# A change to a kernel

A Trainium2 kernel in Tile. Each change is traced through the code before it is run; then its result is given, and at the end why.

## The inputs

From the reference program:

~~~python
D_MODEL = 1024
BATCH = 1
SEQ = 256
DEPTH = 1
N_META = 16
EPS = 1e-6
BLOCK = 128
D_RNN = D_MODEL
RG_BLOCKS = 8
RG_BS = D_RNN // RG_BLOCKS
CONV_W = 4
RG_C = 8.0
MLA_HEADS = 16
Q_LORA = 384
KV_LORA = 256
QK_NOPE = 64
QK_ROPE = 32
V_DIM = 64
ROPE_BASE = 10000.0
PEER_HEADS = 8
PEER_NKEYS = 128
PEER_EXPERTS = PEER_NKEYS * PEER_NKEYS
PEER_QDIM = 256
PEER_TOPK = 16
IN_SIZES = (D_RNN, D_RNN, Q_LORA, KV_LORA, QK_ROPE, D_MODEL, D_MODEL)
IN_SPLITS = tuple(int(s) for s in np.cumsum(IN_SIZES)[:-1])
D_IN = int(sum(IN_SIZES))
DEPTH_2 = 2
N_A_LAYERS = DEPTH_2 // 2
N_B_LAYERS = DEPTH_2 - N_A_LAYERS
HEAD_DIM = 64
SB_HEADS = D_MODEL // HEAD_DIM
SWA_Q_HEADS = D_MODEL // HEAD_DIM
SWA_KV_HEADS = 4
SWA_GROUP = SWA_Q_HEADS // SWA_KV_HEADS
WINDOW = 128
Q_BLOCK = 128
D_FF = 2816
ROPE_THETA = 10000.0
RMS_EPS = 1e-6
FFN_RES_SCALE = 0.5
_drawn_inputs = setup_inputs
def setup_inputs(seed=0):
    out = dict(first_inputs(seed))
    for name, value in second_inputs(seed + 1).items():
        if name != "x":
            out[name + "_2"] = value
    return out
def setup_inputs(seed=0):
    import zlib
    import numpy as np
    out = dict(_drawn_inputs(seed))
    spreads = {}
    factors = {'norm1_g': 3.878,
     'rg_ba': 8.0,
     'rg_bx': 7.241,
     'q_norm_g': 7.607,
     'kv_norm_g': 7.747,
     'final_g': 4.714,
     'ffn1_norm_2': 4.788,
     'mix_norm_2': 3.901,
     'ffn2_norm_2': 5.967,
     'kv_norm_2': 8.0,
     'swa_sinks_2': 53.056,
     'final_norm_2': 8.289}
    for name, (base, spread) in spreads.items():
        noise = np.random.default_rng([zlib.crc32(name.encode()), seed]).standard_normal(out[name].shape)
        drawn = base * np.exp(spread * noise) if base else spread * noise
        out[name] = __import__('jax').numpy.asarray(drawn.astype(out[name].dtype))
    for name, factor in factors.items():
        out[name] = (out[name] * factor).astype(out[name].dtype)
    return out
~~~

## The kernel

This version passes the check below. Parts that the changes do not touch are left out, as marked.

~~~python
from contextlib import ExitStack
import numpy as np
import concourse.bass as bass
import concourse.tile as tile
from concourse import mybir
F32 = mybir.dt.float32
F32R = mybir.dt.float32r
U32 = mybir.dt.uint32
AF = mybir.ActivationFunctionType
OP = mybir.AluOpType
AX = mybir.AxisListType
PSUM = bass.MemoryType.PSUM
D = 1024
KB = 8
NM = 16
S = 256
T = NM + S
EPS = 1e-6
NEG = -1e30
HEADS = 16
FF = 2816
NF = FF // 128
EXP_BLOCKS = 128
NU1 = 66
NU2 = 62
PACE = 1.7
QB = 6
BURST = 1.4
NBURST = 14
NG = S // 4
PV = {}
# ... lines 32 to 37 left out
NPV = _off
CST = {}
_off = 0
for _n, _w in (("ident", 128), ("ones", 128), ("iota", 128), ("half", 2)):
    CST[_n] = (_off, _w)
    _off += _w
NCST = _off
# ... lines 45 to 53 left out
    C2[_n] = (_off, _w)
    _off += _w
NC2 = _off
SHIFT = {'norm2': 192, 'f10': 32, 'mix0': 32, 'f20': 224, 'kvn2': 32, 'f11': 208, 'mix1': 32, 'f21': 80}
class Pool:
    def __init__(self, pool, unit=64):
        self.pool, self.unit = pool, unit
    def tile(self, shape, dt, shift=None, **kw):
        n, o = int(np.prod(shape[1:])), (shift or 0) // 4
        m = -(-(n if shift is None else n + 60) // self.unit) * self.unit
        if m == n:
            return self.pool.tile(list(shape), dt, **kw)
        t = self.pool.tile([shape[0], m], dt, **kw)[:, o:o + n]
        names = "abcde"[:len(shape) - 1]
        sizes = dict(zip(names, shape[1:]))
        return t if len(names) == 1 else t.rearrange(f"p ({' '.join(names)}) -> p {' '.join(names)}", **sizes)
def sbuf(ctx, tc, name, bufs, unit=64):
    return Pool(ctx.enter_context(tc.tile_pool(name=name, bufs=bufs)), unit)
class Slots:
    def __init__(self):
        self.all, self.occ, self.clock = [], {}, 0
    def add(self, ap, until=1 << 30):
        self.all.append([ap, until, self.clock])
    def take(self, j):
        free = [s for s in self.all if j < s[1] and not any(o is s for o in self.occ.values())]
        if not free:
            return None
        s = min(free, key=lambda s: (s[1], s[2]))
        self.occ[j] = s
        return s[0]
    def free(self, j):
        self.clock += 1
        self.occ.pop(j)[2] = self.clock
class Norm:
    def __init__(self, net, pool, h, scale, junk, outs, final=None):
        self.net, self.pool, self.h, self.scale, self.junk = net, pool, h, scale, junk
        self.outs, self.final = outs, final
        self.x = final[0] if final else net.halves(h)
        self.ss = pool.tile([128, 4], F32, name="ss")
        self.s2 = pool.tile([128, 4], F32, name="s2") if final else None
        self.p = None
    def take(self, i, acc):
        nc, tb = self.net.nc, i // 2
# ... lines 97 to 101 left out
        else:
            nc.vector.scalar_tensor_tensor(self.h[:, tb, s], acc, self.scale, self.h[:, tb, s], op0=OP.mult, op1=OP.add)
        if self.final:
            nc.vector.tensor_mul(out=self.x[i], in0=self.h[:, tb, s], in1=self.final[1][i % 2])
        if i < 3:
            self.square(i)
    def square(self, i):
        act = self.net.nc.scalar.activation
        s = slice((i % 2) * 512, (i % 2) * 512 + 512)
        act(self.junk[i], self.h[:, i // 2, s], AF.Square, scale=1.0 / 32, accum_out=self.ss[:, i:i + 1])
        if self.final:
            act(self.junk[i], self.x[i], AF.Square, scale=1.0 / 32, accum_out=self.s2[:, i:i + 1])
    def trans(self, i):
        net, (tb, hf) = self.net, divmod(i, 2)
        if self.p is None:
            bk = [net.ps.tile([128, 512], F32, name="b", tag="b") for _ in range(4)]
            self.p = [bk[k // 2][:, (k % 2) * S:(k % 2 + 1) * S] for k in range(KB)]
        for j in range(4):
            net.nc.tensor.transpose(self.p[4 * hf + j][:, tb * 128:tb * 128 + 128], self.x[i][:, j * 128:j * 128 + 128],
                                    net.ident)
    def finish(self):
        net = self.net
        (hi, lo), gain = self.outs[0]
        for hf in range(2):
            if hf:
                self.trans(3)
                self.square(3)
            for k in range(4 * hf, 4 * hf + 4):
                net.split(hi[:, k, :], lo[:, k, :], self.p[k], gain[:, k:k + 1])
    def more(self):
        for (hi, lo), gain in self.outs[1:]:
            for k in range(KB):
                self.net.split(hi[:, k, :], lo[:, k, :], self.p[k], gain[:, k:k + 1])
    def factor(self):
        net, nc, half = self.net, self.net.nc, self.net.c("half")[:, 0:1]
        self.r = r = self.pool.tile([128, 8], F32, name="r")
        for tb in range(2):
            q, t, r12 = (r[:, 2 * i + tb:2 * i + tb + 1] for i in (0, 1, 3))
            a, b = slice(2 * tb, 2 * tb + 1), slice(2 * tb + 1, 2 * tb + 2)
            if self.final:
                nc.gpsimd.tensor_scalar(q, self.ss[:, a], self.ss[:, b], EPS, op0=OP.add, op1=OP.add)
                nc.gpsimd.tensor_add(out=t, in0=self.s2[:, a], in1=self.s2[:, b])
                nc.gpsimd.tensor_scalar(t, q, EPS, t, op0=OP.mult, op1=OP.add)
                nc.gpsimd.tensor_tensor(out=r12, in0=t, in1=half, op=OP.pow)
            else:
                net.rstd(r12, self.ss[:, a], self.ss[:, b])
        return r[:, 6:8]
    def spread(self, pool):
        net = self.net
        p = net.bank(S)
        for tb in range(2):
            d = net.diag(pool, self.r[:, 6 + tb:7 + tb], tb)
            net.nc.tensor.matmul(p[:, tb * 128:tb * 128 + 128], net.ones, d, start=True, stop=True)
        self.rb = pool.tile([128, S], F32, name="rb", bufs=1)
        net.nc.scalar.activation(self.rb, p, AF.Copy)
        return self.rb
class Net:
    def __init__(self, ctx, tc, A):
        self.tc, self.nc, self.A = tc, tc.nc, A
        self.base = sbuf(ctx, tc, "base", 1)
        self.ps = ctx.enter_context(tc.tile_pool(name="ps", bufs=4, space=PSUM))
        self.plan, self.di, self.si, self.li, self.ci = [], 0, 0, 0, 0
        self.raw, self.hi, self.lo = {}, {}, {}
        self.rs, self.hs, self.ls = Slots(), Slots(), Slots()
        self.places(self.base, 2, 4, 4)
        self.RA, self.SA, self.done = 6, 3, 0
        self.b2 = 1 << 30
        self.cst = self.base.tile([128, NCST], F32, name="cst")
        self.pv = self.base.tile([128, NPV], F32, name="pv")
        self.ident = self.c("ident")
        self.ones = self.c("ones")
    def places(self, pool, nr, nh, nl, until=1 << 30):
        for n, k, sl in (("raw", nr, self.rs), ("whi", nh, self.hs), ("wlo", nl, self.ls)):
            for i in range(k):
                dt = F32 if n == "raw" else F32R
                sl.add(pool.tile([128, 1024], dt, name=f"{n}{i}", bufs=1), until)
    def c(self, n):
        o, w = CST[n]
        return self.cst[:, o:o + w]
    def g(self, n, k=None):
        o, w = PV[n]
        return self.pv[:, o:o + w] if k is None else self.pv[:, o + k:o + k + 1]
# ... lines 184 to 205 left out
    def prefetch(self, i):
        nc = self.nc
        while self.di < min(i + self.RA, len(self.plan)):
            j = self.di
            t = self.rs.take(j)
            if t is None:
                break
            self.raw[j] = t
            nc.sync.dma_start(out=t, in_=self.plan[j])
            self.di += 1
    def losplits(self, n):
        while self.li <= n and self.li < self.si:
            j = self.li
            t = self.ls.take(j)
            if t is None:
                assert j > self.ci
                break
            self.lo[j] = t
            self.nc.vector.tensor_sub(out=t, in0=self.raw.pop(j), in1=self.hi[j].bitcast(F32))
            self.rs.free(j)
            self.li += 1
    def chunk(self):
        i = self.ci
        self.pump(i)
        self.ci += 1
        return self.hi.pop(i), self.lo.pop(i)
    def chunks(self, n):
        i = self.ci
        self.pump(i, 5)
        self.losplits(i + n - 1)
        self.ci += n
        return [(self.hi.pop(j), self.lo.pop(j)) for j in range(i, i + n)]
    def lin_b(self, ps, w, c0, xT, nk, n0, n1):
        self.lin_bs([(ps, w)], c0, xT, nk, n0, n1)
    def lin_bs(self, pairs, c0, xT, nk, n0, n1, ks=None):
        mm = self.nc.tensor.matmul
        xhi, xlo = xT
        for k in ks or range(nk):
            s = slice(c0 + k * 128, c0 + (k + 1) * 128)
            for ps, (whi, wlo) in pairs:
                mm(ps, whi[:, s], xhi[:, k, n0:n1], start=(k == 0), stop=False)
                mm(ps, whi[:, s], xlo[:, k, n0:n1], start=False, stop=False)
                mm(ps, wlo[:, s], xhi[:, k, n0:n1], start=False, stop=(k == nk - 1))
    def row_a(self, acc, w, xT, k, first, last):
        mm = self.nc.tensor.matmul
        whi, wlo = w
        xhi, xlo = xT
        for tb in range(2):
            t = slice(tb * 128, (tb + 1) * 128)
            for h in range(2):
                mm(acc[tb * 2 + h], xhi[:, k, t], whi[:, h * 512:(h + 1) * 512], start=first, stop=False)
            for h in range(2):
                mm(acc[tb * 2 + h], xhi[:, k, t], wlo[:, h * 512:(h + 1) * 512], start=False, stop=False)
            for h in range(2):
                mm(acc[tb * 2 + h], xlo[:, k, t], whi[:, h * 512:(h + 1) * 512], start=False, stop=last)
    def accs(self, n):
        return [self.ps.tile([128, 512], F32, name="acc", tag="acc")[:, :S] for _ in range(n)]
    def acc4(self):
        return [self.ps.tile([128, 512], F32, name="acc", tag="acc") for _ in range(4)]
    def bank(self, n=512, p=128):
        t = self.ps.tile([128, 512], F32, name="b", tag="b")
        return t[:p, :n]
    def split(self, hi, lo, src, scale=None):
        nc = self.nc
        if scale is None:
            nc.scalar.activation(hi, src, AF.Copy)
            nc.vector.tensor_sub(out=lo, in0=src, in1=hi.bitcast(F32))
        else:
            nc.scalar.activation(hi, src, AF.Identity, scale=scale)
            nc.vector.scalar_tensor_tensor(lo, src, scale, hi.bitcast(F32), op0=OP.mult, op1=OP.subtract)
    def tail(self, acc, rows, norm=None):
        mm = self.nc.tensor.matmul
        n = len(rows)
        for i in range(4):
            t = slice((i // 2) * 128, (i // 2) * 128 + 128)
            c = slice((i % 2) * 512, (i % 2) * 512 + 512)
            for j, ((whi, wlo), (xhi, xlo), k) in enumerate(rows):
                mm(acc[i], xhi[:, k, t], whi[:, c], start=False, stop=False)
                mm(acc[i], xhi[:, k, t], wlo[:, c], start=False, stop=False)
                mm(acc[i], xlo[:, k, t], whi[:, c], start=False, stop=j == n - 1)
            if norm:
                norm.take(i, acc[i])
        if norm:
            norm.finish()
    def rstd(self, r, a, b, p=128):
        nc = self.nc
        nc.gpsimd.tensor_scalar(r, a, b, EPS, op0=OP.add, op1=OP.add)
        nc.gpsimd.tensor_tensor(out=r, in0=r, in1=self.c("half")[:p, 0:1], op=OP.pow)
    def diag(self, pool, r, tb):
        d = pool.tile([128, 128], F32, name=f"dg{tb}", bufs=1)
        self.nc.vector.tensor_scalar(d, self.ident, r, None, op0=OP.mult)
        return d
    def residual(self, pool, h, acc, scale, final=None, ahead=False):
# ... lines 299 to 301 left out
        ss = pool.tile([128, 4], F32, name="ss")
        s2 = pool.tile([128, 4], F32, name="s2")
        r = pool.tile([128, 8], F32, name="r")
        dg = []
        for tb in range(2):
# ... lines 307 to 334 left out
    def to_T(self, outs, x, dg, by_k=False):
        nc = self.nc
        bk = [self.ps.tile([128, 512], F32, name=n, tag=n) for n in ("b", "b", "acc", "acc", "acc", "acc")]
        p = [bk[k][:, :S] if k < 6 else bk[k - 2][:, S:2 * S] for k in range(KB)]
        order = [(tb, k) for tb in range(2) for k in range(KB)]
        for tb, k in sorted(order, key=lambda o: o[::-1]) if by_k else order:
            xb = x[2 * tb + k // 4][:, (k % 4) * 128:(k % 4 + 1) * 128]
            nc.tensor.matmul(p[k][:, tb * 128:tb * 128 + 128], xb, dg[tb], start=True, stop=True)
        def out(hi, lo, gain):
            for k in range(KB):
                self.split(hi[:, k, :], lo[:, k, :], p[k], gain[:, k:k + 1])
        (hi, lo), gain = outs[0]
# ... lines 347 to 349 left out
    def halves(h):
        return [h[:, i // 2, (i % 2) * 512:(i % 2) * 512 + 512] for i in range(4)]
    def bcast(self, dst, src, n):
        self.nc.scalar.dma_start(out=dst, in_=bass.AP(tensor=src.tensor, offset=src.offset, ap=[[0, 128], [1, n]]))
    def plan_block1(self):
        A, p = self.A, self.plan
# ... lines 356 to 368 left out
    def block1(self, h, spool):
        nc, tc, A = self.nc, self.tc, self.A
        mm = nc.tensor.matmul
        with ExitStack() as ctx:
# ... lines 373 to 376 left out
            def T8(name, dt=F32, n=T):
                t = big.tile([128, KB, T], dt, name=name, tag="t8")
                return t if n == T else t[:, :, :n]
            def T1(name, shape, dt=F32):
                n = shape[0] * shape[1]
                t = big.tile([128, KB * T], dt, name=name, tag="t8")[:, :n]
                return t.rearrange("p (a b) -> p a b", b=shape[1])
            def W1(n=T):
                return sm.tile([128, T], F32, name="w1", bufs=5)[:, :n]
# ... lines 386 to 392 left out
            c1 = one.tile([128, NC1], F32, name="c1")
# ... lines 394 to 403 left out
            ss = sm.tile([128, 6], F32, name="ss")
            sq = T1("sq", (2, D))
            r = sm.tile([128, 2], F32, name="r")
            rm = sm.tile([16, 1], F32, name="rm")
            dm = sm.tile([16, 16], F32, name="dm")
            g1 = self.g("norm1")
            hs = self.halves(h)
            def sums(i, x, acc, dve):
                c = sq[:x.shape[0], i // 2, (i % 2) * 512:(i % 2) * 512 + 512]
                if dve:
                    nc.vector.scalar_tensor_tensor(c, x, 1.0 / 1024, x, op0=OP.mult, op1=OP.mult, accum_out=acc)
                else:
                    nc.scalar.activation(c, x, AF.Square, scale=1.0 / 32, accum_out=acc)
# ... lines 417 to 437 left out
            krr = one.tile([128, T], F32, name="krr")
            ckvT = (one.tile([128, 2, T], F32R, name="ckvhi"), one.tile([128, 2, T], F32R, name="ckvlo"))
            cqT = (one.tile([128, 3, S], F32R, name="cqhi"), one.tile([128, 3, S], F32R, name="cqlo"))
            CB = ((ckv, 2, 256, T, self.g("kvn"), ckvT, ((0, 128), (128, 128), (256, 16))),
                  (cq, 3, 384, S, self.g("qn"), cqT, ((0, 128), (128, 128))))
            cs = sm.tile([128, 5], F32, name="cs", bufs=1)
            def cnorm1():
                nc.vector.memset(cs, 1.0)
                col = 0
                for src, nb, n, width, gain, dst, tbs in CB:
# ... lines 448 to 452 left out
                    for t0, m in tbs:
                        jk = sm.tile([128, 128], F32, name="cd", bufs=5)
# ... lines 455 to 459 left out
            def cnorm2():
                col, ds = 0, []
                for src, nb, n, width, gain, dst, tbs in CB:
                    for t0, m in tbs:
                        d = sm.tile([128, 128], F32, name="cd", bufs=5)
                        nc.vector.tensor_scalar(d[:m, :m], self.ident[:m, :m], cs[:m, col:col + 1], None, op0=OP.mult)
                        ds.append(d)
                        col += 1
                return ds
            def cnorm2mm(ds):
                ps = []
                for src, nb, n, width, gain, dst, tbs in CB:
                    p = self.bank(width)
                    ps.append(p)
                    for t0, m in tbs:
                        d = ds.pop(0)
                        mm(p[:, t0:t0 + m], self.ones[:m, :], d[:m, :m], start=True, stop=True)
                return ps
            def cnorm3(i, p):
                src, nb, n, width, gain, dst, tbs = CB[i]
                ys = []
                for b in range(nb):
                    ys.append(W1(width))
                    nc.vector.scalar_tensor_tensor(ys[b], src[:, b, :], gain[:, b:b + 1], p, op0=OP.mult, op1=OP.mult)
                    nc.scalar.activation(dst[0][:, b, :], ys[b], AF.Copy)
                return i, ys
            def cnorm4(i, ys):
                hi, lo = CB[i][5]
                for b, y in enumerate(ys):
                    nc.vector.tensor_sub(out=lo[:, b, :], in0=y, in1=hi[:, b, :].bitcast(F32))
# ... lines 490 to 504 left out
            NKT = 4
            kts = [one.tile([128, T], F32, name=f"kt{i}") for i in range(NKT)]
# ... lines 507 to 510 left out
            xrp = [one.tile([128, T + 3], F32, name=f"xrp{i}") for i in range(2)]
# ... lines 512 to 514 left out
            def rgates(c):
                for w, b, dst in ((rga, "ba", rr), (rgx, "bx", iy)):
                    p = self.bank(T)
                    mm(p, w[:, c, :], y[:, c, :], start=True, stop=True)
                    nc.scalar.activation(dst[:, c, :], p, AF.Sigmoid, bias=self.g(b, c))
                nc.gpsimd.tensor_mul(out=iy[:, c, :], in0=iy[:, c, :], in1=y[:, c, :])
# ... lines 521 to 554 left out
            v = one.tile([128, 3, D], F32, name="v")
# ... lines 556 to 567 left out
            c8 = one.tile([128, 16], F32, name="c8")
            with ExitStack() as c2:
                tmp = sbuf(c2, tc, "b1lam", 1, 8)
                e, d, z, z2, q = (tmp.tile([128, 8], F32, name=n) for n in ("le", "ld", "lz", "lz2", "lq"))
# ... lines 572 to 591 left out
            def rnn_exp(c):
                nc.scalar.activation(a[:, c, :], rr[:, c, :], AF.Exp, scale=c8[:, c:c + 1])
                nc.scalar.activation(rr[:, c, :], rr[:, c, :], AF.Tanh, scale=c8[:, 8 + c:9 + c])
                st["d", c] = d = W1()
                nc.gpsimd.tensor_mul(out=d, in0=a[:, c, :], in1=a[:, c, :])
            def rnn_u2(c):
                d = st.pop(("d", c))
                nc.vector.scalar_tensor_tensor(rr[:, c, :], d, 1.0, rr[:, c, :], op0=OP.add, op1=OP.mult)
            def rnn_scan(c):
                u = W1()
                nc.gpsimd.tensor_mul(out=u, in0=rr[:, c, :], in1=iy[:, c, :])
                hs = W1()
                nc.vector.tensor_tensor_scan(hs, a[:, c, :], u, 0.0, op0=OP.mult, op1=OP.add)
                nc.gpsimd.tensor_mul(out=gel[:, c, :], in0=hs[:, NM:], in1=gel[:, c, :])
# ... lines 606 to 608 left out
            RNG = ((0, 0, 144), (1, 144, 416))
            def proj(pr):
# ... lines 611 to 614 left out
                qp = sm.tile([128, 2, S], F32, name="qp")
# ... lines 616 to 619 left out
                p = self.ps.tile([128, 512], F32, name="acc", tag="acc")[:, :T]
# ... lines 621 to 623 left out
            def gate(i):
                p = self.bank(S)
                self.lin_b(p, self.chunk(), 0, n1, KB, NM, T)
                nc.scalar.activation(sg[i // 8][:, i % 8, :], p, AF.Copy)
            def score(hh):
                qp, kt = st.pop(("q", hh)), kts[hh % NKT]
                p = self.ps.tile([128, 512], F32, name="acc", tag="acc")
                mm(p[:, 0:144], qp[:, 0:128], kt[:, 0:144], start=True, stop=True)
                mm(p[:, 144:416], qp[:, 128:256], kt, start=True, stop=True)
                s = sm.tile([128, 416], F32, name="s", bufs=3)
                mx = sm.tile([128, 6], F32, name="mx", bufs=3)
# ... lines 635 to 642 left out
                st["s", hh] = (s, mx)
            def norm(hh):
                s, mx = st["s", hh]
                nc.vector.reciprocal(mx[:, 4:6], mx[:, 4:6])
                for j, c0, c1_ in RNG:
                    nc.vector.tensor_scalar(s[:, c0:c1_], s[:, c0:c1_], mx[:, 4 + j:5 + j], None, op0=OP.mult)
            def transp(hh):
# ... lines 650 to 656 left out
                pt = sm.tile([128, 384], F32, name="pt")
                nc.scalar.activation(pt, p, AF.Copy)
                ptm = sm.tile([16, S], F32, name="ptm")
                nc.vector.tensor_copy(out=ptm, in_=pm)
                st["p", hh] = (pt, ptm)
            def pv(hh):
# ... lines 663 to 665 left out
                if hh % 2 == 0:
                    st["o"] = self.ps.tile([128, 512], F32, name="acc", tag="acc")
# ... lines 668 to 704 left out
            ya = [self.ps.tile([128, 512], F32, name="acc", tag="acc")[:, :S] for _ in range(2)]
# ... lines 706 to 740 left out
    def plan_peer(self):
        A, p = self.A, self.plan
        V = A["peer_v"]
# ... lines 744 to 759 left out
    def peer(self, h, dg, spool):
        nc, tc, A = self.nc, self.tc, self.A
        mm = nc.tensor.matmul
        with ExitStack() as ctx:
            one = sbuf(ctx, tc, "p1", 1)
            wctx = ctx.enter_context(ExitStack())
            ring = one.tile([128, EXP_BLOCKS, S], F32, name="ring")
            work = sbuf(wctx, tc, "p2", 1).tile([128, 2560], F32, name="work")
            top = ring[:, 112:, :].rearrange("p a b -> p (a b)")
            used = [0, 0]
            def carve(shape, dt=F32, src=0):
                n = int(np.prod(shape))
                t = (top, work)[src][:, used[src]:used[src] + n]
                used[src] += n
                assert used[src] <= (4096, 2560)[src]
                t = t if dt == F32 else t.bitcast(dt)
                names = "abcde"[:len(shape)]
                return t.rearrange(f"p ({' '.join(names)}) -> p {' '.join(names)}", **dict(zip(names, shape)))
# ... lines 778 to 801 left out
            def query(hd, units):
# ... lines 803 to 819 left out
                units += [unit(hd, s, (0,)), unit(hd, s, (1,))] if hd == 0 else [unit(hd, s, (0, 1))]
            def top16(vals, idx, src, scr):
                nc.vector.max(out=vals[:, 0:8], in_=src)
                nc.vector.max_index(out=idx[:, 0:8], in_max=vals[:, 0:8], in_values=src)
                nc.vector.match_replace(out=scr, in_to_replace=vals[:, 0:8], in_values=src, imm_value=-3e38)
                yield
                nc.vector.max(out=vals[:, 8:16], in_=scr)
                nc.vector.max_index(out=idx[:, 8:16], in_max=vals[:, 8:16], in_values=scr)
                yield
# ... lines 829 to 855 left out
            def ublock(b):
                n = 4 * built[0]
                if b < NU1 + 2:
                    if b % 2 == 0:
                        pair["p"] = self.ps.tile([128, 512], F32, name="b", tag="b")
# ... lines 861 to 875 left out
            def topk_step(n):
                for _ in range(n):
                    if cur[0] is None:
                        if not units:
                            return
                        cur[0] = units.pop(0)
                    if next(cur[0], "end") == "end":
                        cur[0] = None
# ... lines 884 to 914 left out
            for c0, n in ((0, 2), (2, 1)):
                p = self.ps.tile([128, 512], F32, name="acc", tag="acc")
# ... lines 917 to 927 left out
            def onehots(g):
                if g >= NG:
                    return
                t0 = 4 * g
                e, a = et[g % 3], at[g % 2]
                for i in range(4):
                    nc.scalar.activation(e[:, i, :], iota, AF.Abs, bias=rT[:, 1, t0 + i:t0 + i + 1])
                nc.scalar.activation(e, e, AF.Relu, scale=-1.0, bias=1.0)
                for i in range(4):
                    nc.vector.tensor_scalar(a[:, i, :], iota, rT[:, 0, t0 + i:t0 + i + 1], rT[:, 2, t0 + i:t0 + i + 1],
                                            op0=OP.is_equal, op1=OP.mult)
                st[g] = (e, a)
            def group(g, nb):
                t0 = 4 * g
                e, a = st.pop(g)
                p = self.ps.tile([128, 512], F32, name="acc", tag="acc")
                for i in range(4):
                    mm(p[:, i * 128:(i + 1) * 128], e[:, i, :], a[:, i, :], start=True, stop=True)
                pg = p.rearrange("p (t b) -> p b t", b=128)
                onehots(g + 2)
                nc.vector.tensor_mul(out=ring[:, :nb, t0:t0 + 4], in0=pg[:, :nb, :], in1=ring[:, :nb, t0:t0 + 4])
                if nb < EXP_BLOCKS:
                    nc.scalar.activation(ring[:, nb:, t0:t0 + 4], pg[:, nb:, :], AF.Copy)
                built[0] = g + 1
# ... lines 952 to 965 left out
            def coef(b2):
                hi, lo = cT[b2] = cp.tile([128, 2, S], F32R, name="chi"), cp.tile([128, 2, S], F32R, name="clo")
                self.split(hi.rearrange("p a b -> p (a b)"), lo.rearrange("p a b -> p (a b)"),
                           ring[:, 2 * b2:2 * b2 + 2, :].rearrange("p a b -> p (a b)"))
            def room(b, n=4):
                return ring[:, b:b + n, :].rearrange("p a b -> p (a b)")
# ... lines 972 to 1008 left out
    def plan_ffn(self, l, f):
        A, p = self.A, self.plan
        wi, wo = A[f"ffn{f}_in"][l], A[f"ffn{f}_out"][l]
        for j in range(NF):
            p.append(wi[2 * j])
            p.append(wi[2 * j + 1])
            if 2 <= j < NF - 1:
                p.append(wo[(j - 2) * 128:(j - 1) * 128, :])
        for j in range(NF - 3, NF):
            p.append(wo[j * 128:(j + 1) * 128, :])
    def plan_block2(self):
        A, p = self.A, self.plan
        self.b2 = len(p)
        self.plan_ffn(0, 1)
        for k in range(8):
# ... lines 1024 to 1038 left out
            p.append(A["swa_o"][k])
        self.plan_ffn(1, 2)
    def xT(self, pool, tag="x", shift=0):
        return tuple(pool.tile([128, KB, S], F32R, shift=shift, name=tag + n) for n in ("hi", "lo"))
    def ffn(self, sm, xT, n0, norm=None):
        nc = self.nc
        acc = None
        hT = {}
        for j in range(NF):
            if j == 0:
                pg, pu = self.accs(2)
                self.lin_bs(list(zip((pg, pu), self.chunks(2))), 0, xT, KB, 0, S)
                rb = n0.spread(sm)
            else:
                pg, pu = self.bank(S), self.bank(S)
                self.lin_b(pg, self.chunk(), 0, xT, KB, 0, S)
                self.lin_b(pu, self.chunk(), 0, xT, KB, 0, S)
            s = sm.tile([128, S], F32, name="silu")
            nc.vector.tensor_mul(out=s, in0=pg, in1=rb)
            nc.scalar.activation(s, s, AF.Silu)
            nc.vector.tensor_mul(out=pu, in0=pu, in1=rb)
            nc.vector.tensor_mul(out=s, in0=s, in1=pu)
            hi = sm.tile([128, 1, S], F32R, name="fhi", bufs=4)
            lo = sm.tile([128, 1, S], F32R, name="flo", bufs=4)
            self.split(hi[:, 0, :], lo[:, 0, :], s)
            hT[j] = (hi, lo)
            if 2 <= j < NF - 1:
                if j == 2:
                    acc = self.acc4()
                self.row_a(acc, self.chunk(), hT.pop(j - 2), 0, j == 2, False)
        self.tail(acc, [(w, hT.pop(NF - 3 + i), 0) for i, w in enumerate(self.chunks(3))], norm)
        return acc
    def out_proj(self, oT, norm):
        acc = self.acc4()
        for k in range(KB - 3):
            self.row_a(acc, self.chunk(), oT, k, k == 0, False)
            yield
        self.tail(acc, [(w, oT, KB - 3 + i) for i, w in enumerate(self.chunks(3))], norm)
        yield
    def stick(self, pool, sm, xT, cc, n0, norm):
        nc = self.nc
        mm = nc.tensor.matmul
        v = pool.tile([128, 2, D], F32, name="sbv")
        oT = self.xT(pool, "o")
        acc = self.acc4()
        for k in range(KB):
            self.row_a(acc, self.chunk(), xT, k, k == 0, k == KB - 1)
        rb = n0.spread(sm)
# ... lines 1087 to 1089 left out
        smask = cc["smask"][:, None, :].to_broadcast([128, 2, 128])
        def diag(t):
            return t.rearrange("p (a b) -> p a b", b=128)[:, 0:3:2, :]
        NG = 4
        qk, Z, E, LB = {}, {}, {}, {}
        def X(c):
            qk[c] = []
            for n, sc in (("q", 0.125), ("k", 1.0)):
                p = self.bank(S)
                self.lin_b(p, self.chunk(), 0, xT, KB, 0, S)
                t = sm.tile([128, S], F32, name="sb" + n)
                nc.vector.scalar_tensor_tensor(t, p, sc, rb, op0=OP.mult, op1=OP.mult)
                qk[c].append(t)
        def zz(c):
            q, k = qk.pop(c)
            for j in range(2):
                r = slice(j * 64, j * 64 + 64)
                p = self.ps.tile([128, 512], F32, name="acc", tag="acc")[:, :384]
                mm(p[:, 0:256], k[r, 0:128], q[r, :], start=True, stop=True)
                mm(p[:, 256:384], k[r, 128:256], q[r, 128:256], start=True, stop=True)
                e = sm.tile([128, 384], F32, name="e", bufs=3 * NG)
                nc.scalar.activation(e, p, AF.Abs)
                z = sm.tile([128, 384], F32, name="z", bufs=2 * NG)
# ... lines 1113 to 1115 left out
        def logs(g):
            for i in range(g * NG, g * NG + NG):
                e, z = E[i], Z[i]
                nc.scalar.activation(e, e, AF.Ln, bias=1.0)
                lb = sm.tile([128, 384], F32, name="lb", bufs=NG)
                nc.vector.scalar_tensor_tensor(lb, z, 0.0, e, op0=OP.min, op1=OP.subtract)
                nc.vector.tensor_sub(out=z, in0=lb, in1=z)
                nc.gpsimd.tensor_mul(out=diag(z), in0=diag(z), in1=smask)
                LB[i] = lb
        def suffix(g):
            for i in range(g * NG, g * NG + NG):
                z = Z.pop(i)
                p = self.bank(384)
                mm(p, cc["tri"], z, start=True, stop=False)
                mm(p[:, 128:256], self.ones, z[:, 256:384], start=False, stop=True)
                nc.vector.tensor_add(out=LB[i], in0=LB[i], in1=p)
        def weights(g):
            for i in range(g * NG, g * NG + NG):
                nc.scalar.activation(E[i], LB.pop(i), AF.Exp)
                nc.vector.tensor_mul(out=diag(E[i]), in0=diag(E[i]), in1=smask)
        def outs(g):
            for i in range(g * NG, g * NG + NG):
                w = E.pop(i)
                if i % 2 == 0:
                    tag = "acc" if g < n - 2 else "b"
                    po = self.ps.tile([128, 512], F32, name=tag, tag=tag)
                r = slice((i % 2) * 64, (i % 2) * 64 + 64)
                vc = slice(i * 64, i * 64 + 64)
                mm(po[r, :S], v[:, 0, vc], w[:, 0:256], start=True, stop=False)
                mm(po[r, 128:S], v[:, 1, vc], w[:, 256:384], start=False, stop=True)
                if i % 2 == 1:
                    self.split(oT[0][:, i // 2, :], oT[1][:, i // 2, :], po[:, :S])
# ... lines 1148 to 1166 left out
        next(rows)
        outs(n - 2)
        next(rows)
        next(rows)
        suffix(n - 1)
        weights(n - 1)
        next(rows)
        outs(n - 1)
        return next(rows)
    def rope(self, sm, dst, t, cc):
        nc = self.nc
        pp = self.bank(S)
        nc.tensor.matmul(pp, cc["perm"], t, start=True, stop=True)
        nc.gpsimd.tensor_mul(out=dst, in0=t, in1=cc["cos"])
        t2 = sm.tile([128, S], F32, name="rt2")
        nc.vector.tensor_mul(out=t2, in0=pp, in1=cc["sin"])
        nc.vector.tensor_add(out=dst, in0=dst, in1=t2)
    def shared_kv(self, sm, xT, cc, kT, v, n0):
        nc = self.nc
        mm = nc.tensor.matmul
        ts = []
        ps = self.accs(2)
        self.lin_bs(list(zip(ps, self.chunks(2))), 0, xT, KB, 0, S)
        n0.more()
        rb = n0.spread(sm)
        for p in ps:
            t = sm.tile([128, S], F32, name="rt")
            nc.vector.tensor_mul(out=t, in0=p, in1=rb)
            ts.append(t)
        ps = [self.bank(S), self.bank(S)]
        for i in range(2):
            whi, wlo = self.chunk()
            for k in range(4):
                kk = i * 4 + k
                s = slice(k * 256, (k + 1) * 256)
                for tb in range(2):
                    t = slice(tb * 128, (tb + 1) * 128)
                    mm(ps[tb], xT[0][:, kk, t], whi[:, s], start=(kk == 0), stop=False)
                    mm(ps[tb], xT[0][:, kk, t], wlo[:, s], start=False, stop=False)
                    mm(ps[tb], xT[1][:, kk, t], whi[:, s], start=False, stop=(kk == 7))
        for tb in range(2):
            nc.scalar.activation(v[:, tb, :], ps[tb], AF.Copy, scale=n0.r[:, 6 + tb:7 + tb])
        for i in range(2):
            self.rope(sm, kT[:, i, :], ts[i], cc)
    def swa(self, pool, sm, xT, cc, kT, v, sinks, n0, norm):
        nc = self.nc
        mm = nc.tensor.matmul
        oT = self.xT(pool, "o")
        st = {}
        RNG = ((0, 0, 128), (1, 128, 384))
        def X(*cs):
            ps = self.accs(2) if len(cs) == 2 else [self.bank(S)]
            ws = self.chunks(2) if len(cs) == 2 else [self.chunk()]
            self.lin_bs(list(zip(ps, ws)), 0, xT, KB, 0, S)
            if len(cs) == 2:
                n0.spread(sm)
            for c, p in zip(cs, ps):
                st["t", c] = sm.tile([128, S], F32, name="rt")
                nc.vector.scalar_tensor_tensor(st["t", c], p, 0.125, n0.rb, op0=OP.mult, op1=OP.mult)
        def R1(c):
            t = st.pop(("t", c))
            pp = self.bank(S)
            mm(pp, cc["perm"], t, start=True, stop=True)
            q = sm.tile([128, S], F32, name="swq")
            nc.gpsimd.tensor_mul(out=q, in0=t, in1=cc["cos"])
            st["r", c] = (q, pp)
        def R2(c):
            q, pp = st.pop(("r", c))
            t2 = sm.tile([128, S], F32, name="rt2")
            nc.vector.tensor_mul(out=t2, in0=pp, in1=cc["sin"])
            nc.vector.tensor_add(out=q, in0=q, in1=t2)
            st["q", c] = q
        def score(i):
# ... lines 1240 to 1245 left out
            p = self.ps.tile([128, 512], F32, name=tag, tag=tag)
            mm(p[:, 0:128], q[r, 0:128], kT[r, c // 4, 0:128], start=True, stop=True)
            mm(p[:, 128:384], q[r, 128:256], kT[r, c // 4, :], start=True, stop=True)
            s = sm.tile([128, 384], F32, name="z", bufs=8)
            mx = sm.tile([128, 8], F32, name="swmx", bufs=6)
# ... lines 1251 to 1260 left out
        def weights(i):
            s, mx = st["s", i]
            nc.vector.tensor_add(out=mx[:, 4:6], in0=mx[:, 4:6], in1=mx[:, 6:8])
            nc.vector.reciprocal(mx[:, 4:6], mx[:, 4:6])
            for j, c0, c1 in RNG:
                nc.vector.tensor_scalar(s[:, c0:c1], s[:, c0:c1], mx[:, 4 + j:5 + j], None, op0=OP.mult)
        def transp(i):
            s, mx = st.pop(("s", i))
            p = self.bank(384)
            for j in range(3):
                nc.tensor.transpose(p[:, j * 128:(j + 1) * 128], s[:, j * 128:(j + 1) * 128], self.ident)
            pt = sm.tile([128, 384], F32, name="e", bufs=12)
            nc.scalar.activation(pt, p, AF.Copy)
            st["p", i] = pt
        def pv(c):
            tag = "acc" if c < KB - 3 else "b"
            po = self.ps.tile([128, 512], F32, name=tag, tag=tag)
            for half in range(2):
                grp = 2 * (c // 4) + half
                pt = st.pop(("p", 2 * c + half))
                vc = slice(grp * 64, grp * 64 + 64)
                o = po[half * 64:half * 64 + 64, :S]
                mm(o, v[:, 0, vc], pt[:, 0:256], start=True, stop=False)
                mm(o[:, 128:256], v[:, 1, vc], pt[:, 256:384], start=False, stop=True)
            self.split(oT[0][:, c, :], oT[1][:, c, :], po[:, :S])
        rows = self.out_proj(oT, norm)
        FILL = {KB - 1: (1, 1), KB: (1, 1), KB + 1: (1, 0)}
# ... lines 1288 to 1316 left out
    def block2(self, h, out, xT, n0):
        nc, tc, A = self.nc, self.tc, self.A
        with ExitStack() as ctx:
# ... lines 1320 to 1324 left out
            hg = one.tile([128, 2, D], F32, name="hg")
            gain = one.tile([128, D], F32, name="gain")
            c2 = one.tile([128, NC2], F32, name="c2")
            nc.gpsimd.dma_start(out=c2, in_=A["c2"])
            cc = {n: c2[:, o:o + w] for n, (o, w) in C2.items()}
            sinks = one.tile([128, HEADS], F32, name="sinks")
            self.bcast(sinks, A["sinks"], HEADS)
            kT = one.tile([128, 2, S], F32, name="swk")
            v = one.tile([128, 2, 256], F32, name="swv")
            junk = self.halves(hg)
            def norm(scale, *gains):
                outs = [(self.xT((self.xs, pool)[i], "xo"[i], SHIFT[g]), self.g(g)) for i, g in enumerate(gains)]
                n = Norm(self, sm, h, scale, junk, outs)
                return [o[0] for o in outs], n
            (x1,), n1 = norm(0.5, "mix0")
            self.ffn(sm, xT, n0, n1)
            n1.factor()
            (x2,), n2 = norm(1.0, "f20")
            self.stick(pool, sm, x1, cc, n1, n2)
            n2.factor()
            (x3, xF), n3 = norm(0.5, "kvn2", "f11")
            self.ffn(sm, x2, n2, n3)
            n3.factor()
            self.shared_kv(sm, x3, cc, kT, v, n3)
            (x4,), n4 = norm(0.5, "mix1")
            self.ffn(sm, xF, n3, n4)
            n4.factor()
            (x5,), n5 = norm(1.0, "f21")
            self.swa(pool, sm, x4, cc, kT, v, sinks, n4, n5)
            n5.factor()
            self.bcast(gain, A["final_norm"], D)
            acc = self.ffn(sm, x5, n5)
            ss = sm.tile([128, 4], F32, name="ss")
            y = sm.tile([128, 2], F32, name="r")
# ... lines 1359 to 1371 left out
def build(ctx, tc, A):
    net = Net(ctx, tc, A)
    net.plan_block1()
    net.plan_peer()
    net.plan_block2()
    ctx.enter_context(tc.manual_schedule())
    hh = sbuf(ctx, tc, "hres", 1)
    h = hh.tile([128, 2, D], F32, name="h")
    sp = sbuf(ctx, tc, "stats", 2)
    dg = net.block1(h, sp)
    net.xs = sbuf(ctx, tc, "xs", 1)
    net.block2(h, A["out"], *net.peer(h, dg, sp))
def _blk(w):
    k, n = w.shape
    return np.ascontiguousarray(w.reshape(k // 128, 128, n // 128, 128).transpose(2, 1, 0, 3).reshape(n // 128, 128, k))
def _cols(v):
    return np.asarray(v).reshape(-1, 128).T
def layouts(I):
    f = np.float32
    I = {k: np.asarray(v) for k, v in I.items()}
    L = {}
# ... lines 1393 to 1436 left out
    cst = dict(ident=np.eye(128, dtype=f), ones=np.ones((128, 128), f), iota=np.tile(np.arange(128, dtype=f), (128, 1)),
# ... lines 1438 to 1454 left out
    c2 = dict(tri=(i[:, None] > i[None, :]).astype(f), smask=(i[:, None] < i[None, :]).astype(f), perm=perm,
              cos=np.tile(cos, (4, 1)), sin=np.tile(np.concatenate([-sin, sin]), (2, 1)),
# ... lines 1457 to 1459 left out
def kernel(**inputs):
# ... lines 1461 to 1464 left out
    A = {n: nc.dram_tensor(n, a.shape, mybir.dt.from_np(a.dtype), kind="ExternalInput").ap() for n, a in arrays.items()}
    A["G"] = nc.dram_tensor("coef", (128 * 128 * S, 1), F32, kind="Internal").ap()
    A["out"] = nc.dram_tensor("out", (S, D), F32, kind="ExternalOutput").ap()
# ... lines 1468 to 1473 left out
~~~

## The check

Each version is built for the chip and then run in the instruction-level simulator with its race detector on. The run must end, and the outputs must be finite and agree with the reference within bounds. A version can fail by a data race, a semaphore race, a deadlock, NaN or inf, wrong values, a read of memory that it has not written, or a refusal by the build. The simulator fills memory that was never written with NaN and refuses most reads of bytes that still belong to an earlier tile. Tile gives a tile its slot at its first write; tiles of one tag take their slots in the order in which the code first writes them, while other ready work may be reordered; a deadlock over slots is found when the kernel is built.

## Change 1, to the kernel above

~~~diff
--- before.py
+++ after.py
@@ -54,7 +54,7 @@
     C2[_n] = (_off, _w)
     _off += _w
 NC2 = _off
-SHIFT = {'norm2': 192, 'f10': 32, 'mix0': 32, 'f20': 224, 'kvn2': 32, 'f11': 208, 'mix1': 32, 'f21': 80}
+SHIFT = {'norm2': 192, 'f10': 16, 'mix0': 32, 'f20': 16, 'kvn2': 32, 'f11': 16, 'mix1': 32, 'f21': 16}
 class Pool:
     def __init__(self, pool, unit=64):
         self.pool, self.unit = pool, unit
@@ -69,6 +69,11 @@
         return t if len(names) == 1 else t.rearrange(f"p ({' '.join(names)}) -> p {' '.join(names)}", **sizes)
 def sbuf(ctx, tc, name, bufs, unit=64):
     return Pool(ctx.enter_context(tc.tile_pool(name=name, bufs=bufs)), unit)
+class Both(tuple):
+    def __new__(cls, t):
+        b = super().__new__(cls, (t[:, :, :S], t[:, :, S:]))
+        b.both = t
+        return b
 class Slots:
     def __init__(self):
         self.all, self.occ, self.clock = [], {}, 0
@@ -121,17 +126,22 @@
                                     net.ident)
     def finish(self):
         net = self.net
-        (hi, lo), gain = self.outs[0]
         for hf in range(2):
             if hf:
                 self.trans(3)
                 self.square(3)
-            for k in range(4 * hf, 4 * hf + 4):
-                net.split(hi[:, k, :], lo[:, k, :], self.p[k], gain[:, k:k + 1])
+            self.splits(self.outs[0], 4 * hf, 4 * hf + 4)
     def more(self):
-        for (hi, lo), gain in self.outs[1:]:
-            for k in range(KB):
-                self.net.split(hi[:, k, :], lo[:, k, :], self.p[k], gain[:, k:k + 1])
+        for o in self.outs[1:]:
+            self.splits(o, 0, KB)
+    def splits(self, out, k0, k1):
+        nc, ((hi, lo), gain) = self.net.nc, out
+        for k in range(k0, k1, 2):
+            for j in (k, k + 1):
+                nc.scalar.activation(hi[:, j, :], self.p[j], AF.Identity, scale=gain[:, j:j + 1])
+            for j in (k, k + 1):
+                nc.vector.scalar_tensor_tensor(lo[:, j, :], self.p[j], gain[:, j:j + 1], hi[:, j, :].bitcast(F32),
+                                               op0=OP.mult, op1=OP.subtract)
     def factor(self):
         net, nc, half = self.net, self.net.nc, self.net.c("half")[:, 0:1]
         self.r = r = self.pool.tile([128, 8], F32, name="r")
@@ -145,13 +155,12 @@
                 nc.gpsimd.tensor_tensor(out=r12, in0=t, in1=half, op=OP.pow)
             else:
                 net.rstd(r12, self.ss[:, a], self.ss[:, b])
-        return r[:, 6:8]
+        self.dg = [net.diag(self.pool, r[:, 6 + tb:7 + tb], tb) for tb in range(2)]
     def spread(self, pool):
         net = self.net
         p = net.bank(S)
         for tb in range(2):
-            d = net.diag(pool, self.r[:, 6 + tb:7 + tb], tb)
-            net.nc.tensor.matmul(p[:, tb * 128:tb * 128 + 128], net.ones, d, start=True, stop=True)
+            net.nc.tensor.matmul(p[:, tb * 128:tb * 128 + 128], net.ones, self.dg[tb], start=True, stop=True)
         self.rb = pool.tile([128, S], F32, name="rb", bufs=1)
         net.nc.scalar.activation(self.rb, p, AF.Copy)
         return self.rb
@@ -237,6 +246,16 @@
         return [(self.hi.pop(j), self.lo.pop(j)) for j in range(i, i + n)]
     def lin_b(self, ps, w, c0, xT, nk, n0, n1):
         self.lin_bs([(ps, w)], c0, xT, nk, n0, n1)
+    def lin_2(self, pairs, x2, nk):
+        mm = self.nc.tensor.matmul
+        for k in range(nk):
+            s = slice(k * 128, (k + 1) * 128)
+            for ps, (whi, wlo) in pairs:
+                mm(ps, whi[:, s], x2.both[:, k], start=(k == 0), stop=False)
+                mm(ps[:, :S], wlo[:, s], x2[0][:, k, :], start=False, stop=(k == nk - 1))
+    def fold(self, dst, ps):
+        self.nc.scalar.activation(dst, ps[:, S:], AF.Copy)
+        self.nc.vector.tensor_add(out=dst, in0=ps[:, :S], in1=dst)
     def lin_bs(self, pairs, c0, xT, nk, n0, n1, ks=None):
         mm = self.nc.tensor.matmul
         xhi, xlo = xT
@@ -259,7 +278,7 @@
             for h in range(2):
                 mm(acc[tb * 2 + h], xlo[:, k, t], whi[:, h * 512:(h + 1) * 512], start=False, stop=last)
     def accs(self, n):
-        return [self.ps.tile([128, 512], F32, name="acc", tag="acc")[:, :S] for _ in range(n)]
+        return [self.ps.tile([128, 512], F32, name="acc", tag="acc") for _ in range(n)]
     def acc4(self):
         return [self.ps.tile([128, 512], F32, name="acc", tag="acc") for _ in range(4)]
     def bank(self, n=512, p=128):
@@ -276,6 +295,8 @@
     def tail(self, acc, rows, norm=None):
         mm = self.nc.tensor.matmul
         n = len(rows)
+        if norm:
+            self.losplits(self.si - 1)
         for i in range(4):
             t = slice((i // 2) * 128, (i // 2) * 128 + 128)
             c = slice((i % 2) * 512, (i % 2) * 512 + 512)
@@ -1039,25 +1060,29 @@
             p.append(A["swa_o"][k])
         self.plan_ffn(1, 2)
     def xT(self, pool, tag="x", shift=0):
-        return tuple(pool.tile([128, KB, S], F32R, shift=shift, name=tag + n) for n in ("hi", "lo"))
+        return Both(pool.tile([128, KB, 2 * S], F32R, shift=shift, name=tag))
     def ffn(self, sm, xT, n0, norm=None):
         nc = self.nc
         acc = None
         hT = {}
         for j in range(NF):
+            s = sm.tile([128, S], F32, name="silu")
+            su = sm.tile([128, S], F32, name="up")
             if j == 0:
                 pg, pu = self.accs(2)
-                self.lin_bs(list(zip((pg, pu), self.chunks(2))), 0, xT, KB, 0, S)
+                self.lin_2(list(zip((pg, pu), self.chunks(2))), xT, KB)
                 rb = n0.spread(sm)
+                self.fold(s, pg)
             else:
-                pg, pu = self.bank(S), self.bank(S)
-                self.lin_b(pg, self.chunk(), 0, xT, KB, 0, S)
-                self.lin_b(pu, self.chunk(), 0, xT, KB, 0, S)
-            s = sm.tile([128, S], F32, name="silu")
-            nc.vector.tensor_mul(out=s, in0=pg, in1=rb)
+                pg, pu = self.bank(), self.bank()
+                self.lin_2([(pg, self.chunk())], xT, KB)
+                self.fold(s, pg)
+                self.lin_2([(pu, self.chunk())], xT, KB)
+            nc.vector.tensor_mul(out=s, in0=s, in1=rb)
             nc.scalar.activation(s, s, AF.Silu)
-            nc.vector.tensor_mul(out=pu, in0=pu, in1=rb)
-            nc.vector.tensor_mul(out=s, in0=s, in1=pu)
+            self.fold(su, pu)
+            nc.vector.tensor_mul(out=su, in0=su, in1=rb)
+            nc.vector.tensor_mul(out=s, in0=s, in1=su)
             hi = sm.tile([128, 1, S], F32R, name="fhi", bufs=4)
             lo = sm.tile([128, 1, S], F32R, name="flo", bufs=4)
             self.split(hi[:, 0, :], lo[:, 0, :], s)
@@ -1185,14 +1210,14 @@
         nc = self.nc
         mm = nc.tensor.matmul
         ts = []
-        ps = self.accs(2)
+        ps = [p[:, :S] for p in self.accs(2)]
         self.lin_bs(list(zip(ps, self.chunks(2))), 0, xT, KB, 0, S)
-        n0.more()
         rb = n0.spread(sm)
         for p in ps:
             t = sm.tile([128, S], F32, name="rt")
             nc.vector.tensor_mul(out=t, in0=p, in1=rb)
             ts.append(t)
+        n0.more()
         ps = [self.bank(S), self.bank(S)]
         for i in range(2):
             whi, wlo = self.chunk()
@@ -1215,7 +1240,7 @@
         st = {}
         RNG = ((0, 0, 128), (1, 128, 384))
         def X(*cs):
-            ps = self.accs(2) if len(cs) == 2 else [self.bank(S)]
+            ps = [p[:, :S] for p in self.accs(2)] if len(cs) == 2 else [self.bank(S)]
             ws = self.chunks(2) if len(cs) == 2 else [self.chunk()]
             self.lin_bs(list(zip(ps, ws)), 0, xT, KB, 0, S)
             if len(cs) == 2:
@@ -1328,7 +1353,8 @@
             nc.gpsimd.dma_start(out=c2, in_=A["c2"])
             cc = {n: c2[:, o:o + w] for n, (o, w) in C2.items()}
             sinks = one.tile([128, HEADS], F32, name="sinks")
-            self.bcast(sinks, A["sinks"], HEADS)
+            src = A["sinks"]
+            nc.gpsimd.dma_start(out=sinks, in_=bass.AP(tensor=src.tensor, offset=src.offset, ap=[[0, 128], [1, HEADS]]))
             kT = one.tile([128, 2, S], F32, name="swk")
             v = one.tile([128, 2, 256], F32, name="swv")
             junk = self.halves(hg)
~~~

### Trace

1. Hunks in order.
   - `SHIFT`: byte offsets for f10, f20, f11 and f21 become 16.
   - `Both`: a tuple of two slices of one tile, plus `.both`.
   - `finish`/`more`/`splits`: the splits are issued in pairs, reading `self.p[j]` (PSUM tag "b").
   - `factor` builds `self.dg` (tags dg0, dg1, bufs=1); `spread` only uses it.
   - `lin_2`, `fold`: a 512-column matmul into one bank, then a fold of its halves.
   - `accs` returns whole banks (tag "acc").
   - `tail` calls `losplits(self.si - 1)`.
   - `xT`: one [128, 8, 512] tile in place of two.
   - `ffn`: new tile "up", with folds.
   - `shared_kv`: slices the accs, and `n0.more()` moves below `spread` and the "rt" loop.
   - `swa`: slices the accs.
   - `block2`: the sinks DMA moves to the gpsimd queue.

2. Layout of `xT`. n = 8*512 = 4096. A shift that is not None gives m = ceil(4156/64)*64 = 4160, and o = 16/4 = 4, so the slice 4:4100 lies inside 4160. With shift 0, o = 0. Old cost: two tiles of 2112 words, 16896 B. New cost: 16640 B. `t[:, :, :S]` is hi and `t[:, :, S:]` is lo. Unpacking `xhi, xlo = xT` still works in `row_a` and `lin_bs`. Old names were "xhi"/"xlo" and "ohi"/"olo"; the new "x" and "o" keep the two families apart. How `peer` builds the xT it returns is left out, so whether it carries `.both` is not judged.

3. Does `lin_2` accumulate correctly? Trip k=0: `mm(ps, whi, x2.both[:, k], start=True)` clears the bank's bits and writes columns 0..511, with whi·xhi low and whi·xlo high. Then `mm(ps[:, :S], wlo, x2[0])` adds onto columns 0..255, whose bits are set. Middle trip k=4: both add. Last trip k=7: the first adds to all 512 columns and the second adds to the low half with stop=True. The high half gets no stop; the Trainium skill's PSUM page says the last flag has no observable effect. `suffix` also puts its stop only on columns 128:256 before the whole of p is read. Width is 512 fp32, exactly one bank. Low plus high equals the former three products.

4. `fold`: ScalarE copies `ps[:, S:]` into dst, then VectorE adds `ps[:, :S]` and dst. Could the two engines collide in one bank? The add reads dst, which the Scalar copy writes, so the add waits for it. VectorE has only one PSUM input. In `ffn`, `s` is written by a fold before `tensor_mul`, and `su` by `self.fold(su, pu)` before its multiply. For j=0, `rb` comes from `spread` before use and stays for j=1..21. "up" costs 1024 B per buffer; the bufs of `sm` are left out, so no total is formed.

5. `self.dg` lifetime. The tags have bufs=1. n3 is the long case: `n3.factor()`, `spread` in `shared_kv`, then `spread` again in `ffn(sm, xF, n3, n4)`, then `n4.factor()`. No other factor intervenes, so dg lives through both reads and is replaced afterwards. Diag input r[:, 6+tb] is r12, written on gpsimd just before. The removed return value has no printed user.

6. `tail` with `losplits(self.si - 1)`. The arguments were evaluated first, so `chunks(3)` has advanced ci by 3. Could the assert `j > self.ci` trip? With the 4 base wlo slots alone, three would hold the current chunks if earlier ones were freed. j = ci would take the fourth, and j = ci+1 would find none and satisfy the assert. Each j < si already has `hi[j]`. The freeing lies in the left-out `pump`, and the printed lines show no failure.

7. `splits`: k0..k1 steps by 2 with j in (k, k+1), covering 0..3, 4..7 and 0..7. hi[j] is written before lo[j] reads it. The operands match the old `split`. The sinks DMA repeats the pattern of `bcast` with no cast; reads of sinks are ordered by the tile. `src` is a local name that block2's printed lines do not otherwise use.

8. `shared_kv` and the "b" banks. The pool has `bufs=4`, with tags "acc" and "b": four banks each, eight in all. n3 is built by `norm(0.5, "kvn2", "f11")`, so it has two outs. `trans` takes `bk = [... tag="b"] for _ in range(4)`, which is all four b slots, and p[0..7] live in them. `finish` reads p[0..7] for outs[0] only. The second read of p[0..7], for f11, is `more()`. So after the f-tail, all four b tiles still have pending readers.

9. What needs a b slot next? `chunks(2)` with `accs(2)` uses tag "acc", which is fine. Old order: `n0.more()`, then `rb = n0.spread(sm)`, so bk[0] had its last reader in front. New order: `spread` runs first, and `p = net.bank(S)` is a fifth "b" tile. Its first write is `matmul(p[:, ...], net.ones, self.dg[tb])`. That needs bk[0] released, and the release depends on every accessor of bk[0], including `splits(o, 0, KB)` at j=0,1 in `more()`.

10. Where do those readers sit? ScalarE in code order has `activation(self.rb, p, AF.Copy)` and then `more`'s `activation(hi[:, 0, :], self.p[0], ...)`. VectorE has `tensor_mul(out=t, in0=p, in1=rb)` twice, then `more`'s subtracts. ScalarE is strict FIFO per the Trainium skill's TensorE page. The rb copy waits for the ones matmul, the matmul waits for the release of bk[0], and the release waits for `more`'s Scalar and Vector reads. Those reads stand behind the rb copy and the rb multiplies, so the cycle closes.

11. Could the order be changed by the scheduler? `more`'s first activation needs only p, the gain and the xF tile, whose earlier "o" user is finished, so a reordering scheduler could lift it ahead. But `build` enters `tc.manual_schedule()` and the kernel hand-places its work, so emission in code order is what these lines point to. This is the one escape.

12. Other spreads: n1, n2, n4 and n5 have one out, so `finish` holds the last read of p and their b slots free before `spread`. Only `shared_kv` has a second out pending.

13. Weighing: the arithmetic, layout, folds and dg lifetime close. The moved `n0.more()` leaves all four "b" banks held while `spread` asks for a fifth, and the readers that would free one are queued behind the copy that needs it. The forecast is a deadlock over PSUM slots, found when the kernel is built. The remaining doubt is whether the scheduler may lift `more`'s reads.

Verdict before the run: it deadlocks (chance of passing: 24 in 100).

### Result

The version deadlocked.

~~~text
DeadlockException: Deadlock detected!
Tile b_15468 (needed by I-15469, InstMatmult from kernel.py::163) is waiting for a slot of tag 'b' (without tag= or offset=, a tile's tag is its name) of pool 'ps' (bufs=4); all of that tag's slots are held by b_15341, b_15342, b_15343, b_15344.
If the tiles on a line above must be live at the same time, raise bufs= for their tag or give some of them another tag.
  line 1494, in kernel: with tile.TileContext(nc) as tc:
~~~

## Trying a fix

Steps 8 to 10 found this fault. The matmul at line 163 is the one in `spread`; its bank is b_15468, and b_15341 to b_15344 are the four banks of `trans`. A repair must issue their f11 reads before that matmul, by restoring the place of `n0.more()`.

~~~diff
--- before.py
+++ after.py
@@ -1213,4 +1213,5 @@
         ps = [p[:, :S] for p in self.accs(2)]
         self.lin_bs(list(zip(ps, self.chunks(2))), 0, xT, KB, 0, S)
+        n0.more()
         rb = n0.spread(sm)
         for p in ps:
@@ -1218,5 +1219,4 @@
             nc.vector.tensor_mul(out=t, in0=p, in1=rb)
             ts.append(t)
-        n0.more()
         ps = [self.bank(S), self.bank(S)]
         for i in range(2):
~~~

With `more` in front, all 16 of its reads precede the matmul of `spread` and depend on nothing behind it, so the four banks come free. The patch adds no tile and changes no operand. The two "acc" banks stay held across `more`, which needs none. What remains is a second fault that the deadlock hid: the folds and the `both` tile in left-out lines. That doubt is moderate to small. Chance of passing: 86 in 100.

The patched version passed the check.

The run confirms that `more` ahead of `spread` breaks the cycle, and that the deadlock hid no fault that the check finds; the patched version was not run on a chip. It cures the fault and gives up one line's move: the `rb` and "rt" work no longer precedes the f11 splits. "A repair must issue their f11 reads before that matmul" is false: two of four "acc" slots are free there for the tile of `spread`.

## Why change 1 failed

The check's rules and the manual schedule decide the case: a tile takes its slot at its first write, tiles of one tag are first written in code order, and `tc.manual_schedule()` keeps each engine's instructions in code order. The fifth "b" tile therefore needs a slot whose last readers do not wait on that tile. Before the change, `n0.more()` stood ahead of `rb = n0.spread(sm)`, so those readers came first. After it, those reads stand behind the `rb` copy and the multiplies by `rb`, which wait for that tile. The message gives no lines for the holders, but the patch moved only `n0.more()` and passed, which bears out that they are the tiles of `trans` that `more` reads.

On a chip. The build stops while the instructions are being ordered, so no program exists and nothing reaches a chip.

The trace in hindsight. The forecast was right, and steps 8 to 10 decided it. The result settles the doubt of step 11: the reads of `more` were not lifted ahead. Step 6 rested on the left-out `pump` for the freeing of `wlo` slots and for `hi[j]`. Step 12's "Only `shared_kv` has a second out pending" did not cover the norm returned by `peer`, whose lines are left out. The patched version keeps the `tail`, `dg` and `xT` changes and passed, so their doubts close too, though no run tested them alone.

To carry over. When a change moves the last readers of tiles below the first write of another tile of the same tag, count the live tiles of that tag against bufs. If no slot is free, check whether the reads that would free one wait for the new tile, through data or because they stand behind its readers on an engine whose order is fixed, as `tc.manual_schedule()` fixes it.
